# A change to a kernel

A Trainium2 kernel in raw Bass for eight cores. Each change is traced through the code before it is run; then its result is given, and at the end why.

## The inputs

From the reference program:

~~~python
D_MODEL = 1024
BATCH = 8
SEQ = 4096
DEPTH = 2
N_MIXERS = 2
N_POOL_LAYERS = (DEPTH + 1) // 2
N_ATTN_LAYERS = DEPTH // 2
POOL_WINDOWS = (2, 4, 8, 16)
N_POOL_GROUPS = len(POOL_WINDOWS)
POOL_GC = D_MODEL // N_POOL_GROUPS
HEAD_DIM = 64
N_HEADS = D_MODEL // HEAD_DIM
N_KV_HEADS = 4
N_GROUPS = N_HEADS // N_KV_HEADS
WINDOW = 128
BLOCK = 128
QKV_DIM = (N_HEADS + 2 * N_KV_HEADS) * HEAD_DIM
D_FF = 2816
CONV_W = 3
RMS_EPS = 1e-6
def setup_inputs(seed: int = 0) -> dict:
    key = jax.random.key(seed)
    ks = jax.random.split(key, 16)
    f32 = jnp.float32
    nrm = lambda k, shape, s: jax.random.normal(k, shape, f32) * s
    return {
        "x": nrm(ks[0], (BATCH, SEQ, D_MODEL), 1.0),
        "pool_w": nrm(ks[1], (N_POOL_LAYERS, N_POOL_GROUPS, POOL_GC, POOL_GC), POOL_GC ** -0.5),
        "pool_b": nrm(ks[2], (N_POOL_LAYERS, N_POOL_GROUPS, POOL_GC), 0.02),
        "pool_scale": 1.0 + nrm(ks[3], (N_POOL_LAYERS, D_MODEL), 0.05),
        "attn_w_qkv": nrm(ks[4], (N_ATTN_LAYERS, D_MODEL, QKV_DIM), D_MODEL ** -0.5),
        "attn_b_qkv": nrm(ks[5], (N_ATTN_LAYERS, QKV_DIM), 0.02),
        "attn_sinks": nrm(ks[6], (N_ATTN_LAYERS, N_HEADS), 0.5),
        "attn_w_o": nrm(ks[7], (N_ATTN_LAYERS, N_HEADS * HEAD_DIM, D_MODEL), (N_HEADS * HEAD_DIM) ** -0.5),
        "norm_mix": 1.0 + nrm(ks[8], (DEPTH, D_MODEL), 0.05),
        "norm_ffn": 1.0 + nrm(ks[9], (DEPTH, D_MODEL), 0.05),
        "ffn_w_in": nrm(ks[10], (DEPTH, D_MODEL, 2 * D_FF), D_MODEL ** -0.5),
        "ffn_conv_w": nrm(ks[11], (DEPTH, CONV_W, 2 * D_FF), CONV_W ** -0.5),
        "ffn_conv_b": nrm(ks[12], (DEPTH, 2 * D_FF), 0.02),
        "ffn_w_out": nrm(ks[13], (DEPTH, D_FF, D_MODEL), D_FF ** -0.5),
        "norm_f": 1.0 + nrm(ks[14], (D_MODEL,), 0.05),
    }
~~~

## The kernel

This version passes the check below. Parts that the changes do not touch are left out, as marked.

~~~python
import numpy as np
from contextlib import ExitStack
import concourse.bass as bass
import concourse.mybir as mybir
from concourse.bass_utils import run_bass_kernel_spmd
F32 = mybir.dt.float32
BF16 = mybir.dt.bfloat16
AF = mybir.ActivationFunctionType
ALU = mybir.AluOpType
D = 1024
KC = 8
T = 512
FF = 2816
FC = 22
NSLOT = 4
SLOTC = 4096
EPS = 1e-6
CASTC = 4096
HEADS = [h for cc in range(2) for i in range(4) for h in (8 * cc + i, 8 * cc + 4 + i)]
COLS = {}
_off = 2048
for _l in range(2):
# ... lines 23 to 33 left out
NW = _off
L1_OFF = COLS[("q", 1, 0)][0]
NPIECE0 = 19
P_G = 0
P_PB = 40
P_PS = 48
P_BQ = 56
P_BK = 64
P_SK = 68
P_CW = 76
P_CB = P_CW + 264
P_BV = P_CB + 88
P_IC = P_BV + 256
P_PBS = P_IC + 64
P_SE = P_PBS + 8
NP = P_SE + 8
def cw_col(l, tap, jj, ag):
    return P_CW + ((l * 3 + tap) * FC + jj) * 2 + ag
def cb_col(l, jj, ag):
    return P_CB + (l * FC + jj) * 2 + ag
def build(S):
    NT = S // T
    nc = bass.Bass("TRN2", target_bir_lowering=False)
    x_d = nc.dram_tensor("x", [NT, 128, KC * T], F32, kind="ExternalInput").ap()
    wall_d = nc.dram_tensor("wall", [128, NW], F32, kind="ExternalInput").ap()
    par_d = nc.dram_tensor("par", [128, NP], F32, kind="ExternalInput").ap()
    etab_d = nc.dram_tensor("etab", [128, 4096], F32, kind="ExternalInput").ap()
    out_d = nc.dram_tensor("out", [NT, 128, KC * T], F32, kind="ExternalOutput").ap()
    wbf_d = nc.dram_tensor("wbf", [128, NW], BF16).ap()
    h1_d = nc.dram_tensor("hmid", [NT, 128, KC * T], F32).ap()
    pe, act, dve, pool, sp = nc.tensor, nc.scalar, nc.vector, nc.gpsimd, nc.sync
    with ExitStack() as es:
        def sb(name, shape, dt):
            return es.enter_context(nc.sbuf_tensor(name, shape, dt))
        def sem(name):
            return es.enter_context(nc.semaphore(name))
# ... lines 70 to 76 left out
        hb = [sb(f"h{i}", [128, 8, 512], F32) for i in range(3)]
# ... lines 78 to 80 left out
        actb = sb("actb", [128, FC, 512], BF16)
# ... lines 82 to 84 left out
        TA = [sb(f"ta{i}", [128, 2, 512], F32) for i in range(4)]
        WIN = [[sb(f"win{s}{k}", [128, 2, 528], F32) for k in range(3)] for s in range(2)]
        PT = [WIN[1][1 + i].reshape([128, 1056])[:, 0:1024].bitcast(BF16).rearrange("p (s c) -> p s c", s=4) for i in range(2)]
        rsP, rsN, rsF = sb("rsP", [128, 512], F32), sb("rsN", [128, 512], F32), sb("rsF", [128, 512], F32)
        halo = sb("halo", [128, 8, 16], F32)
# ... lines 90 to 92 left out
        ps = [es.enter_context(nc.psum_tensor(f"ps{i}", [128, 512], F32)) for i in range(8)]
        l_par, l_etab, l_pw = sem("l_par"), sem("l_etab"), sem("l_pw")
        l_cast = sem("l_cast")
# ... lines 96 to 98 left out
        l_h = [sem(f"l_h{i}") for i in range(3)]
        st_h = [sem(f"st_h{i}") for i in range(3)]
# ... lines 101 to 108 left out
        v_add, v_p, v_ic, v_fx, v_hm, v_hn, v_mx = sem("v_add"), sem("v_p"), sem("v_ic"), sem("v_fx"), sem("v_hm"), sem("v_hn"), sem("v_mx")
        v_t1, v_t0, v_y, v_v, v_pt = sem("v_t1"), sem("v_t0"), sem("v_y"), sem("v_v"), sem("v_pt")
        v_o, v_ho, v_fin = sem("v_o"), sem("v_ho"), sem("v_fin")
        g_ini, g_corr, g_fix, g_act, g_pt = sem("g_ini"), sem("g_corr"), sem("g_fix"), sem("g_act"), sem("g_pt")
        g_add, g_fin = sem("g_add"), sem("g_fin")
        def pc(col):
            return par[:, col:col + 1]
        NF = 2 * NT
        NCAST = -(-(NW - L1_OFF) // CASTC)
        def attn_window(f):
            return NT - 1 <= f < NF - 1
# ... lines 120 to 129 left out
        def piece(kind, f, k):
            i = number[kind, f, k]
            s = i % NSLOT
            if i < NPIECE0:
                return s, l_c[s], 16 * (i // NSLOT + 1)
            return s, l_w[s], 16 * (i // NSLOT - (NPIECE0 - 1 - s) // NSLOT)
# ... lines 136 to 144 left out
        RS = {"P": rsP, "N": rsN, "F": rsF}
        GAIN = {("P", 0): 0, ("N", 0): 1, ("P", 1): 2, ("N", 1): 3, ("F", 1): 4}
        CH = (6, 7, 4, 5, 2, 3, 0, 1)
        SET = {3: 0, 2: 1, 1: 0, 0: 1}
        def units(m, u):
            return 4 * m + 4 - u
        def adds(m, u):
            if m == 0:
                return {2: 0, 1: 6}[u]
            return 10 + 20 * (m - 1) + {3: 0, 2: 8, 1: 14, 0: 18}[u]
        def y_bank(f, d):
            if attn_window(f):
                return (6, 7, 6, 7, 6, 7, 6, 5)[d]
            return (6, 5)[d % 2]
        Q_BANK = (6, 2, 3, 4, 5, 0, 1, 6)
        def scr(n):
            return WIN[0][(n % 6) // 2][:, n % 2, :]
        def dinv(c):
            return WIN[1][0][:, c % 2, 0:512]
        def sync_program():
            def load_h(f):
                if f >= 3:
                    sp.wait_ge(st_h[f % 3], 16 * (f // 3))
                if f >= NT:
                    g = f - NT
                    sp.wait_ge(st_h[g % 3], 16 * (g // 3 + 1))
                src = x_d[f] if f < NT else h1_d[f - NT]
                for half in range(2):
                    sp.dma_start(out=hb[f % 3][:, 4 * half:4 * half + 4, :],
                                 in_=src[:, 2048 * half:2048 * half + 2048]).then_inc(l_h[f % 3], 16)
            def store_h(f):
                if f < NT:
                    sp.wait_ge(v_y, 8 * f + 8)
                    sp.dma_start(out=h1_d[f], in_=hb[f % 3][:, :, :]).then_inc(st_h[f % 3], 16)
                else:
                    if f < NF - 1:
                        sp.wait_ge(g_fin, 8 * (f - NT) + 8)
                    else:
                        sp.wait_ge(v_fin, 8)
                    sp.dma_start(out=out_d[f - NT], in_=hb[f % 3][:, :, :]).then_inc(st_h[f % 3], 16)
            def piece_free(i):
                kind, f, k = order[i]
                if kind == "in":
                    sp.wait_ge(pe_u, 44 * f + 4 * k + 4)
                elif kind == "out":
                    sp.wait_ge(pe_y, 8 * f + k + 1)
                elif kind == "q":
                    sp.wait_ge(pe_q, 8 * (f - NT) + 4 * k + 4)
                elif kind == "kv":
                    sp.wait_ge(pe_v, 4 * (f - NT) + 4)
                else:
                    sp.wait_ge(pe_o, 8 * (f - NT) + 4 * k + 4)
            sp.dma_start(out=par[:, :], in_=par_d[:, :]).then_inc(l_par, 16)
            load_h(0)
            for i in range(NPIECE0):
                off, ncols = COLS[order[i][0], 0, order[i][2]]
                s = i % NSLOT
                sp.wait_ge(l_c[s], 16 * (i // NSLOT + 1))
                sp.dma_start(out=wbf_d[:, off:off + ncols], in_=wslot[s][:, 0:ncols]).then_inc(st_w[s], 16)
                if i == 1:
                    load_h(1)
                if i == 10:
                    load_h(2)
            for i in range(NPIECE0, len(order)):
                kind, f, k = order[i]
                if kind == "in" and f >= 1:
                    if f - 1 < NT:
                        if k == 4:
                            store_h(f - 1)
                        if k == 7 and f >= 1 and f + 2 < NF:
                            load_h(f + 2)
                    elif k == 9:
                        store_h(f - 1)
                if kind == "q" and k == 1 and f - 2 >= NT and f + 1 < NF:
                    load_h(f + 1)
                off, ncols = COLS[kind, 0 if f < NT else 1, k]
                s = i % NSLOT
                piece_free(i - NSLOT)
# ... lines 223 to 227 left out
                if f == NT:
                    sp.wait_ge(l_cast, 16 * NCAST)
                sp.dma_start(out=wslot[s][:, 0:ncols], in_=wbf_d[:, off:off + ncols]).then_inc(l_w[s], 16)
            store_h(NF - 1)
            for i in range(3):
                sp.wait_ge(st_h[i], 16 * len(range(i, NF, 3)))
        def tensor_program():
            def norm_mm(kind, f, c):
                i = norm_no[kind, f]
                pe.wait_ge(a_sq, 8 * i + c + 1)
                if c == 0:
                    if i > 0:
                        pe.wait_ge(a_ln, i)
                    if kind == "N" and attn_window(f - 1):
                        pe.wait_ge(v_y, 8 * (f - 1) + 6)
                pe.matmul(ps[7][:, :], ones_bf[:, :], sqb[(8 * i + c) % 3][:, :], start=(c == 0), stop=(c == 7)).then_inc(pe_nrm, 1)
            def in_projection(l, f):
                for j in range(11):
                    s, loaded, got = piece("in", f, j)
                    pe.wait_ge(loaded, got)
                    for sub in range(4):
                        ch = 4 * j + sub
                        k = 22 * f + ch // 2
                        if sub % 2 == 0 and ch >= 6:
                            pe.wait_ge(v_t0, 2 * (k - 3) + 2)
                        if ch == 4 and f > 0:
                            pe.wait_ge(v_y, 8 * f)
                        for kc in range(KC):
                            if ch == 0:
                                pe.wait_ge(v_hn, 8 * f + kc + 1)
                            mm = pe.matmul(ps[ch % 6][:, :], wslot[s][:, kc * 512 + sub * 128: kc * 512 + sub * 128 + 128],
                                           hn[:, kc, :], start=(kc == 0), stop=(kc == KC - 1))
                        mm.then_inc(pe_u, 1)
                        if f == 0 and ch in (1, 3, 5):
                            for c in {1: (0, 1, 2), 3: (3, 4, 5), 5: (6, 7)}[ch]:
                                norm_mm("P", 1, c)
                        if f > NT and ch in (1, 3):
                            norm_mm("F", f - 1, {1: 6, 3: 7}[ch])
            def out_projection(f, lo, hi):
                for n in range(lo, hi):
                    d, kc = divmod(n, FC)
                    b = y_bank(f, d)
                    s, loaded, got = piece("out", f, d)
                    if kc == 0:
                        pe.wait_ge(loaded, got)
                        if d == 0 and f > 0:
                            pe.wait_ge(v_y, 8 * f)
                        if d >= 2:
                            pe.wait_ge(v_y, 8 * f + d - 1)
                        if not attn_window(f):
                            if d == 1:
                                pe.wait_ge(v_t0, 44 * f + 42)
                        elif d == 0:
                            pe.wait_ge(a_q, 8 * (f + 1 - NT) + 8)
                        elif d == 1:
                            pe.wait_ge(a_ln, norm_no["N", f + 1])
                        elif d == 7:
                            pe.wait_ge(a_dl, 8 * (f + 1 - NT) + 8)
                    if d == 0:
                        pe.wait_ge(g_act, 22 * f + kc + 1)
                    mm = pe.matmul(ps[b][:, :], wslot[s][:, kc * 128:(kc + 1) * 128], actb[:, kc, :],
                                   start=(kc == 0), stop=(kc == FC - 1))
                    if kc == FC - 1:
                        mm.then_inc(pe_y, 1)
            def pool_mms(m, lo, hi):
                for j in range(lo, hi):
                    c = CH[j]
                    g = c // 2
                    if j == 0 and m > 0:
                        pe.wait_ge(v_t0, 44 * m)
                    if j >= 5:
                        pe.wait_ge(a_pe, 8 * m + j - 4)
                    pe.wait_ge(v_p, units(m, g))
                    if m == 0:
                        pe.wait_ge(v_fx, 8 - 2 * g)
                    for kc in range(2):
                        col = g * 512 + kc * 256 + (c % 2) * 128
                        mm = pe.matmul(ps[j % 5][:, :], poolw[:, col:col + 128], mx[:, 2 * g + kc, :],
                                       start=(kc == 0), stop=(kc == 1))
                    mm.then_inc(pe_pm, 1)
            def pool_window(f):
                m = f + 1
                out_projection(f, 0, 44)
                for c in range(4):
                    norm_mm("P", f + 2, c)
                pool_mms(m, 0, 2)
                for c in range(4, 8):
                    norm_mm("P", f + 2, c)
                pool_mms(m, 2, 4)
                out_projection(f, 44, 66)
                pool_mms(m, 4, 8)
                out_projection(f, 66, 88)
                for c in range(3):
                    norm_mm("N", m, c)
                out_projection(f, 88, 110)
                for c in range(3, 8):
                    norm_mm("N", m, c)
                out_projection(f, 110, 176)
            def scores(t, c, sp):
                n = 32 * t + 4 * c + 2 * sp
                if c == 0 and sp == 0:
                    pe.wait_ge(a_q, 8 * t + 8)
                    pe.wait_ge(a_k, 2 * t + 2)
                    pe.wait_ge(v_v, 4 * t + 4)
                else:
                    pe.wait_ge(a_ex, n)
                for slot in (2 * sp, 2 * sp + 1):
                    oc = 256 * (slot % 2)
                    if slot == 0:
                        parts = [(-1, 0, 128, 128), (3, 384, 128, 0)] if t > 0 else [(3, 384, 128, 0)]
                    else:
                        parts = [(slot - 1, (slot - 1) * 128, 256, 0)]
                    for (kb, qc, cols, o2) in parts:
                        kc0 = ((4 * t + kb) % 8) * 128
                        for hh in range(2):
                            mm = pe.matmul(ps[hh][:, oc + o2:oc + o2 + cols],
                                           kT[64 * hh:64 * hh + 64, c // 4, kc0:kc0 + 128],
                                           qT[64 * hh:64 * hh + 64, c, qc:qc + cols], start=True, stop=True)
                            if slot % 2 == 1:
                                mm.then_inc(pe_sc, 1)
            def pv(t, c):
                pt = PT[c % 2]
                for which in range(2):
                    bk = 2 + 2 * (c % 2) + which
                    if c >= 2:
                        if which == 0:
                            pe.wait_ge(v_o, 8 * t + c - 1)
                        else:
                            pe.wait_ge(a_dl, 8 * t + c - 1)
                    for qb in range(4):
                        terms = [(qb, 0)] if t == 0 and qb == 0 else [(qb - 1, 128), (qb, 0)]
                        mms = [(kb, po, hh) for (kb, po) in terms for hh in range(2)]
                        for mi, (kb, po, hh) in enumerate(mms):
                            kbi = 0 if kb in (-1, 3) else kb + 1
                            if which == 0:
                                pe.wait_ge(g_pt if hh == 0 else v_pt, 16 * t + 2 * c + kbi // 2 + 1)
                            vs = (4 * t + kb) % 5
                            g = 2 * (c // 4) + hh
                            if which == 0:
                                lhs = vpad[:, vs, g, 64:192] if hh == 0 else vpad[:, vs, g, 0:128]
                            else:
                                lhs = onespad[:, 64:192] if hh == 0 else onespad[:, 0:128]
                            mm = pe.matmul(ps[bk][:, qb * 128:(qb + 1) * 128], lhs,
                                           pt[:, kbi, hh * 256 + po: hh * 256 + po + 128],
                                           start=(mi == 0), stop=(mi == len(mms) - 1))
                    if which == 0:
                        mm.then_inc(pe_num, 1)
                    else:
                        mm.then_inc(pe_den, 1)
            def attention_window(f):
# ... lines 378 to 413 left out
                        norm_mm("P", f + 2, c)
                for sp in range(2):
                    scores(t, 0, sp)
                    out_projection(f, 6 * sp, 6 * sp + 6)
                for c in range(8):
                    if c + 1 < 8:
                        for sp in range(2):
                            scores(t, c + 1, sp)
                            n = 2 * c + 2 + sp
                            out_projection(f, 6 * n, 6 * n + 6)
                    else:
                        out_projection(f, 96, 132)
                    pv(t, c)
# ... lines 427 to 451 left out
            pe.wait_ge(v_ini, 6)
            pe.wait_ge(g_ini, 1)
            for c in range(8):
                norm_mm("P", 0, c)
            pe.wait_ge(l_pw, 16)
            for j in range(8):
                pool_mms(0, j, j + 1)
                if j >= 1:
                    norm_mm("N", 0, j - 1)
            norm_mm("N", 0, 7)
            for f in range(NF):
                in_projection(0 if f < NT else 1, f)
                if f + 1 < NT:
                    pool_window(f)
                elif f + 1 < NF:
                    attention_window(f)
                else:
                    for d in range(8):
                        out_projection(f, 22 * d, 22 * d + 22)
                        if d >= 1:
                            norm_mm("F", f, d - 1)
                    norm_mm("F", f, 7)
        def scalar_program():
            def square(kind, f, c, chunk):
                k = 8 * norm_no[kind, f] + c
                if k >= 3:
                    act.wait_ge(pe_nrm, k - 2)
                act.activation(out=sqb[k % 3][:, :], in_=hb[f % 3][:, chunk, :], func=AF.Square).then_inc(a_sq, 1)
            def rstd(kind, f):
                i = norm_no[kind, f]
                dst = RS[kind]
                act.wait_ge(pe_nrm, 8 * i + 8)
                if kind == "P" and f >= 1:
                    if f - 1 < NT:
                        act.wait_ge(v_sn, 8 * f)
                    else:
                        act.wait_ge(v_mx, 8 * (f - NT))
                if kind == "N" and f >= 1:
                    act.wait_ge(v_hn, 8 * f)
                if kind == "F" and f > NT:
                    act.wait_ge(g_fin, 8 * (f - NT))
                act.activation(out=dst[:, :], in_=ps[7][:, :], func=AF.Ln, bias=epst[:, 0:1], scale=1.0).then_inc(a_ln, 1)
                act.wait_ge(a_ln, i + 1)
                act.activation(out=dst[:, :], in_=dst[:, :], func=AF.Exp, scale=-0.5).then_inc(a_rs, 1)
# ... lines 496 to 500 left out
            def silu(f, jj):
                k = 22 * f + jj
                act.wait_ge(v_t0, 2 * k + 2)
                if f % NT > 0:
                    act.wait_ge(g_fix, fixes(f, jj))
                act.activation(out=TA[k % 4][:, 1, :], in_=TA[k % 4][:, 1, :], func=AF.Silu).then_inc(a_silu, 1)
            def in_projection(l, f):
                for jj in range(FC):
                    k = 22 * f + jj
                    if k >= 4:
                        act.wait_ge(g_act, k - 3)
                    for ag in range(2):
                        ch = 2 * jj + ag
                        act.wait_ge(pe_u, 44 * f + ch + 1)
                        act.activation(out=TA[k % 4][:, ag, :], in_=ps[ch % 6][:, :], func=AF.Identity,
                                       bias=pc(cb_col(l, jj, ag)), scale=pc(cw_col(l, 2, jj, ag))).then_inc(a_id, 1)
                        if f % NT < NT - 1:
                            if f % NT > 0 and jj == 0 and ag == 0:
                                act.wait_ge(g_corr, 4 * (f % NT + l * (NT - 1)))
                            act.copy(ulast[l][:, :, ch], ps[ch % 6][:, 510:512]).then_inc(a_cs, 1)
                    if jj > 0:
                        silu(f, jj - 1)
                    if f > NT and 2 <= jj < 10:
                        act.activation(out=hb[(f - 1) % 3][:, jj - 2, :], in_=hb[(f - 1) % 3][:, jj - 2, :], func=AF.Identity,
                                       scale=pc(P_G + 8 * GAIN["F", 1] + jj - 2)).then_inc(a_fg, 1)
                silu(f, FC - 1)
            def pool_out(m):
                for j in range(8):
                    c = CH[j]
                    act.wait_ge(pe_pm, 8 * m + j + 1)
                    if j >= 2:
                        act.wait_ge(v_hm, 8 * m + j - 1)
                    else:
                        act.wait_ge(v_p, units(m, 1))
                        if m == 0:
                            act.wait_ge(v_fx, 8)
                    act.activation(out=WIN[0][1][:, j % 2, 0:512], in_=ps[j % 5][:, :], func=AF.Identity,
                                   bias=pc(P_PBS + c), scale=pc(P_PS + c)).then_inc(a_pe, 1)
                    if j >= 1:
# ... lines 540 to 564 left out
            def attention_window(f):
                m = f + 1
                t = m - NT
                for c in range(8):
                    act.wait_ge(pe_q, 8 * t + c + 1)
                    act.activation(out=qT[:, c, :], in_=ps[Q_BANK[c]][:, :], func=AF.Identity, bias=pc(P_BQ + c)).then_inc(a_q, 1)
                kcol = ((4 * t) % 8) * 128
                for g in range(2):
                    act.wait_ge(pe_k, 2 * t + g + 1)
                    act.activation(out=kT[:, g, kcol:kcol + 512], in_=ps[2 + g][:, :], func=AF.Identity,
                                   bias=pc(P_BK + g)).then_inc(a_k, 1)
                if f + 2 < NF:
                    pre_norm(f + 2)
                exps(t, 0)
                for c in range(8):
                    if c + 1 < 8:
                        exps(t, c + 1)
                    den(t, c)
                for d in range(8):
                    act.wait_ge(v_ho, 8 * t + d + 1)
                    square("N", m, d, d)
                rstd("N", m)
                if f >= NT:
                    for d in range(8):
                        act.wait_ge(v_y, 8 * f + d + 1)
                        square("F", f, d, d)
                    rstd("F", f)
# ... lines 592 to 598 left out
            for f in range(NF):
# ... lines 600 to 605 left out
                else:
                    for d in range(8):
                        act.wait_ge(v_y, 8 * f + d + 1)
                        square("F", f, d, d)
                    rstd("F", f)
        def fixes(f, jj):
            return FC * (f - 1 - f // NT) + jj + 1
        def vector_program():
            def scaled(kind, f, c, dst, done):
                dve.wait_ge(a_rs, norm_no[kind, f] + 1)
                dve.scalar_tensor_tensor(out=dst, in0=hb[f % 3][:, c, :], scalar=pc(P_G + 8 * GAIN[kind, f // NT] + c),
                                         in1=RS[kind][:, :], op0=ALU.mult, op1=ALU.mult).then_inc(done, 1)
            def unit_in(m, u):
                X = WIN[SET[u]][0]
                if u < 2:
                    dve.wait_ge(v_p, units(m, u + 2))
                    if m == 0:
                        dve.wait_ge(v_fx, 8 - 2 * (u + 2))
                elif m > 0:
                    dve.wait_ge(v_p, units(m - 1, u - 2))
                    if m == 1:
                        dve.wait_ge(v_fx, 8 - 2 * (u - 2))
                if m > 0:
                    dve.wait_ge(v_hs, 4 * m - u)
                dve.tensor_copy(X[:, :, 0:16], halo[:, 2 * u:2 * u + 2, :]).then_inc(v_hp, 1)
                for i in range(2):
                    scaled("P", m, 2 * u + i, X[:, i, 16:528], v_sn)
                if m < NT - 1:
                    dve.wait_ge(v_sn, 8 * m + 8 - 2 * u)
                    dve.wait_ge(v_hp, 4 * m + 4 - u)
                    dve.tensor_copy(halo[:, 2 * u:2 * u + 2, :], X[:, :, 512:528]).then_inc(v_hs, 1)
            def unit_sums(u):
                w = WIN[SET[u]]
                na = {3: 0, 0: 8}[u]
                dve.wait_ge(v_sn, 8 - 2 * u)
                dve.wait_ge(v_hp, 4 - u)
                s0 = 0
                for lv in range(u + 1):
                    sh = 2 ** lv
                    src, dst = (w[0] if lv == 0 else w[1 + (lv - 1) % 2]), w[1 + lv % 2]
                    for i in range(2):
                        if lv > 0:
                            dve.wait_ge(v_add, na + 2 * (lv - 1) + i + 1)
                        dve.tensor_tensor(out=dst[:, i, s0 + sh:528], in0=src[:, i, s0 + sh:528], in1=src[:, i, s0:528 - sh],
                                          op=ALU.add).then_inc(v_add, 1)
                    s0 += sh
            def unit_out(m, u):
                w = WIN[SET[u]]
                S = w[1 + u % 2]
                if m == 0 and u in (3, 0):
                    dve.wait_ge(v_add, {3: 8, 0: 10}[u])
                else:
                    dve.wait_ge(g_add, adds(m, u) + 2 * (u + 1))
                if m > 0:
                    dve.wait_ge(pe_pm, 8 * m)
                dve.scalar_tensor_tensor(out=mx[:, 2 * u:2 * u + 2, :], in0=S[:, :, 16:528], scalar=1.0 / 2 ** (u + 1),
                                         in1=w[0][:, :, 16:528], op0=ALU.mult, op1=ALU.subtract).then_inc(v_p, 1)
                if m == 0:
                    tm = w[1 + (u + 1) % 2]
                    for i in range(2):
                        dve.tensor_tensor(out=tm[:, i, 0:16], in0=S[:, i, 16:32],
                                          in1=par[:, P_IC + u * 16:P_IC + u * 16 + 16], op=ALU.mult).then_inc(v_ic, 1)
                    dve.wait_ge(v_ic, 8 - 2 * u)
                    dve.wait_ge(v_p, 4 - u)
                    for i in range(2):
                        dve.tensor_tensor(out=mx[:, 2 * u + i, 0:16], in0=tm[:, i, 0:16], in1=w[0][:, i, 16:32],
                                          op=ALU.subtract).then_inc(v_fx, 1)
            def pool_add(m, j):
                c = CH[j]
                dve.wait_ge(a_pe, 8 * m + j + 1)
                dve.tensor_tensor(out=hb[m % 3][:, c, :], in0=WIN[0][1][:, j % 2, 0:512], in1=hb[m % 3][:, c, :],
                                  op=ALU.add).then_inc(v_hm, 1)
            def ffn_in(f, c):
                if c == 0:
                    dve.wait_ge(pe_u, 44 * f)
                scaled("N", f, c, hn[:, c, :], v_hn)
# ... lines 682 to 696 left out
            def ffn_add(f, d):
                dve.wait_ge(pe_y, 8 * f + d + 1)
                dve.tensor_tensor(out=hb[f % 3][:, d, :], in0=ps[y_bank(f, d)][:, :], in1=hb[f % 3][:, d, :],
                                  op=ALU.add).then_inc(v_y, 1)
            def pool_window(f):
                m = f + 1
                unit_out(m, 2)
                unit_in(m, 0)
                unit_out(m, 1)
                ffn_add(f, 0)
                unit_out(m, 0)
                ffn_add(f, 1)
                for j in range(4):
                    pool_add(m, j)
                ffn_add(f, 2)
                for j in range(4, 8):
                    pool_add(m, j)
                ffn_add(f, 3)
                ffn_add(f, 4)
                dve.wait_ge(v_hm, 8 * m + 8)
                for c in range(5):
                    ffn_in(m, c)
                ffn_add(f, 5)
                for c in range(5, 8):
                    ffn_in(m, c)
                ffn_add(f, 6)
                ffn_add(f, 7)
# ... lines 724 to 783 left out
                              in1=par[:, P_PS:P_PS + 8], op=ALU.mult).then_inc(v_ini, 1)
            dve.wait_ge(v_ini, 6)
            dve.wait_ge(g_ini, 1)
            unit_in(0, 3)
            unit_in(0, 2)
            unit_sums(3)
            unit_out(0, 3)
            unit_in(0, 1)
            unit_out(0, 2)
            unit_in(0, 0)
            unit_sums(0)
            unit_out(0, 1)
            unit_out(0, 0)
            for j in range(8):
                pool_add(0, j)
            dve.wait_ge(v_hm, 8)
# ... lines 800 to 831 left out
        def gpsimd_program():
# ... lines 833 to 858 left out
                pool.tensor_tensor(out=actb[:, jj, :], in0=TA[k % 4][:, 0, :], in1=TA[k % 4][:, 1, :],
                                   op=ALU.mult).then_inc(g_act, 1)
            def window_sum(m, u, lv, i):
                w = WIN[SET[u]]
                if lv == 0:
                    pool.wait_ge(v_sn, 8 * m + 7 - 2 * u + i)
                    pool.wait_ge(v_hp, 4 * m + 4 - u)
                    if u == 3:
                        pool.wait_ge(v_hm, 8 * m)
                else:
                    pool.wait_ge(g_add, adds(m, u) + 2 * (lv - 1) + i + 1)
                sh = 2 ** lv
                s0 = sh - 1
                src, dst = (w[0] if lv == 0 else w[1 + (lv - 1) % 2]), w[1 + lv % 2]
                pool.tensor_tensor(out=dst[:, i, s0 + sh:528], in0=src[:, i, s0 + sh:528], in1=src[:, i, s0:528 - sh],
                                   op=ALU.add).then_inc(g_add, 1)
            def final_scale(f, c):
                pool.wait_ge(a_fg, 8 * (f - NT) + c + 1)
                pool.wait_ge(a_rs, norm_no["F", f] + 1)
                pool.tensor_tensor(out=hb[f % 3][:, c, :], in0=hb[f % 3][:, c, :], in1=rsF[:, :], op=ALU.mult).then_inc(g_fin, 1)
            def cast_piece(i):
                off, ncols = COLS[order[i][0], 0, order[i][2]]
                s = i % NSLOT
                if i >= NSLOT:
                    pool.wait_ge(st_w[s], 16 * (i // NSLOT))
                    if i - NSLOT < 11:
                        pool.wait_ge(pe_u, 4 * (i - NSLOT) + 4)
                    else:
                        pool.wait_ge(pe_y, i - NSLOT - 10)
                pool.dma_start(out=wslot[s][:, 0:ncols], in_=wall_d[:, off:off + ncols]).then_inc(l_c[s], 16)
            CT = max(1, NT - 2)
            def cast_layer1(f, jj):
                mine = [i for i in range(NCAST) if 1 + i * CT // NCAST == f]
                for n, i in enumerate(mine):
                    if 2 + n * 20 // len(mine) == jj:
                        lo = L1_OFF + i * CASTC
                        hi = min(NW, lo + CASTC)
                        pool.dma_start(out=wbf_d[:, lo:hi], in_=wall_d[:, lo:hi]).then_inc(l_cast, 16)
            SUMS = [(u, lv, i) for u in (3, 2, 1) for lv in range(u + 1) for i in range(2)]
            def gates(l, f):
                if f % NT > 0:
                    first_columns(l, f)
                for jj in range(FC):
                    if jj > 0:
                        gate(l, f, jj - 1)
                    if f % NT > 0:
                        fix(l, f, jj)
                    if f + 1 < NT and 1 <= jj <= len(SUMS):
                        window_sum(f + 1, *SUMS[jj - 1])
                    if f > NT and 3 <= jj < 11:
                        final_scale(f - 1, jj - 3)
                    if f == 0 and jj % 2 == 1 and jj // 2 + NSLOT < NPIECE0:
                        cast_piece(jj // 2 + NSLOT)
                    if 1 <= f < NT:
                        cast_layer1(f, jj)
                gate(l, f, FC - 1)
# ... lines 915 to 928 left out
                        pool.tensor_tensor(out=PT[c % 2][:, 0, 0:128], in0=scr(n)[:, 0:128], in1=e[:, 0:128], op=ALU.mult)
                        pool.tensor_tensor(out=PT[c % 2][:, 1, 0:256], in0=scr(n)[:, 256:512], in1=e,
                                          op=ALU.mult).then_inc(g_pt, 1)
            pool.dma_start(out=poolw[:, :], in_=wall_d[:, 0:2048]).then_inc(l_pw, 16)
            for i in range(NSLOT):
                cast_piece(i)
            pool.memset(halo[:, :, :], 0.0).then_inc(g_ini, 1)
            for u in (2, 1):
                for lv in range(u + 1):
                    for i in range(2):
# ... lines 939 to 959 left out
def _wl(W):
    K, N = W.shape
    kc = K // 128
    return np.ascontiguousarray(W.reshape(kc, 128, N).transpose(1, 0, 2).reshape(128, kc * N))
def _fm(v, n):
    return np.ascontiguousarray(np.asarray(v, np.float32).reshape(n, 128).T)
# ... lines 966 to 982 left out
        win = np.asarray(ffn_w_in, f32)[l]
# ... lines 984 to 1034 left out
def lay(x):
    S = x.shape[0]
    return np.ascontiguousarray(x.reshape(S // T, T, KC, 128).transpose(0, 3, 2, 1).reshape(S // T, 128, KC * T))
def unlay(y):
    nt = y.shape[0]
    return np.ascontiguousarray(y.reshape(nt, 128, KC, T).transpose(0, 3, 2, 1).reshape(nt * T, D))
_CACHE = {}
def run(inputs, S):
    x = np.asarray(inputs["x"], np.float32)
    B = x.shape[0]
# ... lines 1045 to 1055 left out
def kernel(**inputs):
    out, _ = run(inputs, 4096)
    return out
~~~

## The check

Each version is built for the chip and then run in the instruction-level simulator with its race detector on. The run must end, and the outputs must be finite and agree with the reference within bounds. A version can fail by a data race, a semaphore race, a deadlock, NaN or inf, wrong values, a read of memory that it has not written, or a refusal by the build. The simulator fills memory that was never written with NaN and refuses most reads of bytes that still belong to an earlier tile.

## Change 1, to the kernel above

~~~diff
--- before.py
+++ after.py
@@ -146,7 +146,15 @@
         GAIN = {("P", 0): 0, ("N", 0): 1, ("P", 1): 2, ("N", 1): 3, ("F", 1): 4}
         CH = (6, 7, 4, 5, 2, 3, 0, 1)
         SET = {3: 0, 2: 1, 1: 0, 0: 1}
+        FIRST = [actb.reshape([128, FC * 512])[:, 2112 * k:2112 * k + 2112].bitcast(F32).rearrange("p (i t) -> p i t", i=2)
+                 for k in range(5)]
+        def win(m, u):
+            if m == 0 and u < 2:
+                return FIRST[0:3] if u == 1 else FIRST[3:5] + FIRST[3:4]
+            return WIN[SET[u]]
         def units(m, u):
+            if m == 0:
+                return {0: 1, 3: 2, 2: 3, 1: 4}[u]
             return 4 * m + 4 - u
         def adds(m, u):
             if m == 0:
@@ -162,26 +170,10 @@
         def dinv(c):
             return WIN[1][0][:, c % 2, 0:512]
         def sync_program():
-            def load_h(f):
-                if f >= 3:
-                    sp.wait_ge(st_h[f % 3], 16 * (f // 3))
-                if f >= NT:
-                    g = f - NT
-                    sp.wait_ge(st_h[g % 3], 16 * (g // 3 + 1))
-                src = x_d[f] if f < NT else h1_d[f - NT]
+            def load_x(f):
                 for half in range(2):
-                    sp.dma_start(out=hb[f % 3][:, 4 * half:4 * half + 4, :],
-                                 in_=src[:, 2048 * half:2048 * half + 2048]).then_inc(l_h[f % 3], 16)
-            def store_h(f):
-                if f < NT:
-                    sp.wait_ge(v_y, 8 * f + 8)
-                    sp.dma_start(out=h1_d[f], in_=hb[f % 3][:, :, :]).then_inc(st_h[f % 3], 16)
-                else:
-                    if f < NF - 1:
-                        sp.wait_ge(g_fin, 8 * (f - NT) + 8)
-                    else:
-                        sp.wait_ge(v_fin, 8)
-                    sp.dma_start(out=out_d[f - NT], in_=hb[f % 3][:, :, :]).then_inc(st_h[f % 3], 16)
+                    sp.dma_start(out=hb[f][:, 4 * half:4 * half + 4, :],
+                                 in_=x_d[f][:, 2048 * half:2048 * half + 2048]).then_inc(l_h[f], 16)
             def piece_free(i):
                 kind, f, k = order[i]
                 if kind == "in":
@@ -195,28 +187,15 @@
                 else:
                     sp.wait_ge(pe_o, 8 * (f - NT) + 4 * k + 4)
             sp.dma_start(out=par[:, :], in_=par_d[:, :]).then_inc(l_par, 16)
-            load_h(0)
+            for f in range(3):
+                load_x(f)
             for i in range(NPIECE0):
                 off, ncols = COLS[order[i][0], 0, order[i][2]]
                 s = i % NSLOT
                 sp.wait_ge(l_c[s], 16 * (i // NSLOT + 1))
                 sp.dma_start(out=wbf_d[:, off:off + ncols], in_=wslot[s][:, 0:ncols]).then_inc(st_w[s], 16)
-                if i == 1:
-                    load_h(1)
-                if i == 10:
-                    load_h(2)
             for i in range(NPIECE0, len(order)):
                 kind, f, k = order[i]
-                if kind == "in" and f >= 1:
-                    if f - 1 < NT:
-                        if k == 4:
-                            store_h(f - 1)
-                        if k == 7 and f >= 1 and f + 2 < NF:
-                            load_h(f + 2)
-                    elif k == 9:
-                        store_h(f - 1)
-                if kind == "q" and k == 1 and f - 2 >= NT and f + 1 < NF:
-                    load_h(f + 1)
                 off, ncols = COLS[kind, 0 if f < NT else 1, k]
                 s = i % NSLOT
                 piece_free(i - NSLOT)
@@ -228,7 +207,6 @@
                 if f == NT:
                     sp.wait_ge(l_cast, 16 * NCAST)
                 sp.dma_start(out=wslot[s][:, 0:ncols], in_=wbf_d[:, off:off + ncols]).then_inc(l_w[s], 16)
-            store_h(NF - 1)
             for i in range(3):
                 sp.wait_ge(st_h[i], 16 * len(range(i, NF, 3)))
         def tensor_program():
@@ -264,8 +242,11 @@
                         if f > NT and ch in (1, 3):
                             norm_mm("F", f - 1, {1: 6, 3: 7}[ch])
             def out_projection(f, lo, hi):
-                for n in range(lo, hi):
-                    d, kc = divmod(n, FC)
+                out_mms(f, [divmod(n, FC) for n in range(lo, hi)])
+            def out_first(f):
+                out_mms(f, [(d, kc) for (lo, hi) in ((0, 18), (18, FC)) for d in range(2) for kc in range(lo, hi)])
+            def out_mms(f, which):
+                for d, kc in which:
                     b = y_bank(f, d)
                     s, loaded, got = piece("out", f, d)
                     if kc == 0:
@@ -283,7 +264,7 @@
                             pe.wait_ge(a_ln, norm_no["N", f + 1])
                         elif d == 7:
                             pe.wait_ge(a_dl, 8 * (f + 1 - NT) + 8)
-                    if d == 0:
+                    if d < 2:
                         pe.wait_ge(g_act, 22 * f + kc + 1)
                     mm = pe.matmul(ps[b][:, :], wslot[s][:, kc * 128:(kc + 1) * 128], actb[:, kc, :],
                                    start=(kc == 0), stop=(kc == FC - 1))
@@ -299,7 +280,7 @@
                         pe.wait_ge(a_pe, 8 * m + j - 4)
                     pe.wait_ge(v_p, units(m, g))
                     if m == 0:
-                        pe.wait_ge(v_fx, 8 - 2 * g)
+                        pe.wait_ge(v_fx, 2 * units(0, g))
                     for kc in range(2):
                         col = g * 512 + kc * 256 + (c % 2) * 128
                         mm = pe.matmul(ps[j % 5][:, :], poolw[:, col:col + 128], mx[:, 2 * g + kc, :],
@@ -307,22 +288,17 @@
                     mm.then_inc(pe_pm, 1)
             def pool_window(f):
                 m = f + 1
-                out_projection(f, 0, 44)
-                for c in range(4):
+                out_first(f)
+                pool_mms(m, 0, 4)
+                for c in range(8):
                     norm_mm("P", f + 2, c)
-                pool_mms(m, 0, 2)
-                for c in range(4, 8):
-                    norm_mm("P", f + 2, c)
-                pool_mms(m, 2, 4)
-                out_projection(f, 44, 66)
+                    out_projection(f, 44 + 3 * c, 47 + 3 * c)
                 pool_mms(m, 4, 8)
-                out_projection(f, 66, 88)
-                for c in range(3):
+                out_projection(f, 68, 80)
+                for c in range(8):
                     norm_mm("N", m, c)
-                out_projection(f, 88, 110)
-                for c in range(3, 8):
-                    norm_mm("N", m, c)
-                out_projection(f, 110, 176)
+                    out_projection(f, 80 + 5 * c, 85 + 5 * c)
+                out_projection(f, 120, 176)
             def scores(t, c, sp):
                 n = 32 * t + 4 * c + 2 * sp
                 if c == 0 and sp == 0:
@@ -414,13 +390,13 @@
                         norm_mm("P", f + 2, c)
                 for sp in range(2):
                     scores(t, 0, sp)
-                    out_projection(f, 6 * sp, 6 * sp + 6)
+                    out_projection(f, *((0, 9), (9, 12))[sp])
                 for c in range(8):
                     if c + 1 < 8:
                         for sp in range(2):
                             scores(t, c + 1, sp)
-                            n = 2 * c + 2 + sp
-                            out_projection(f, 6 * n, 6 * n + 6)
+                            n = 12 * c + 12
+                            out_projection(f, *((n, n + 9), (n + 9, n + 12))[sp])
                     else:
                         out_projection(f, 96, 132)
                     pv(t, c)
@@ -454,11 +430,11 @@
             for c in range(8):
                 norm_mm("P", 0, c)
             pe.wait_ge(l_pw, 16)
-            for j in range(8):
-                pool_mms(0, j, j + 1)
-                if j >= 1:
-                    norm_mm("N", 0, j - 1)
-            norm_mm("N", 0, 7)
+            pool_mms(0, 0, 5)
+            for c in range(8):
+                norm_mm("N", 0, c)
+                if c < 3:
+                    pool_mms(0, 5 + c, 6 + c)
             for f in range(NF):
                 in_projection(0 if f < NT else 1, f)
                 if f + 1 < NT:
@@ -466,12 +442,33 @@
                 elif f + 1 < NF:
                     attention_window(f)
                 else:
-                    for d in range(8):
+                    out_first(f)
+                    for d in range(2, 8):
                         out_projection(f, 22 * d, 22 * d + 22)
-                        if d >= 1:
-                            norm_mm("F", f, d - 1)
+                        if d == 2:
+                            norm_mm("F", f, 0)
+                        norm_mm("F", f, d - 1)
                     norm_mm("F", f, 7)
         def scalar_program():
+            def load_h(f):
+                act.wait_ge(st_h[f % 3], 16 * (f // 3))
+                if f >= NT:
+                    g = f - NT
+                    act.wait_ge(st_h[g % 3], 16 * (g // 3 + 1))
+                src = x_d[f] if f < NT else h1_d[f - NT]
+                for half in range(2):
+                    act.dma_start(out=hb[f % 3][:, 4 * half:4 * half + 4, :],
+                                 in_=src[:, 2048 * half:2048 * half + 2048]).then_inc(l_h[f % 3], 16)
+            def store_h(f):
+                if f < NT:
+                    act.wait_ge(v_y, 8 * f + 8)
+                    act.dma_start(out=h1_d[f], in_=hb[f % 3][:, :, :]).then_inc(st_h[f % 3], 16)
+                else:
+                    if f < NF - 1:
+                        act.wait_ge(g_fin, 8 * (f - NT) + 8)
+                    else:
+                        act.wait_ge(v_fin, 8)
+                    act.dma_start(out=out_d[f - NT], in_=hb[f % 3][:, :, :]).then_inc(st_h[f % 3], 16)
             def square(kind, f, c, chunk):
                 k = 8 * norm_no[kind, f] + c
                 if k >= 3:
@@ -505,8 +502,13 @@
                     act.wait_ge(g_fix, fixes(f, jj))
                 act.activation(out=TA[k % 4][:, 1, :], in_=TA[k % 4][:, 1, :], func=AF.Silu).then_inc(a_silu, 1)
             def in_projection(l, f):
+                out_at, in_at = (1, 9) if f <= NT else (12, 20)
                 for jj in range(FC):
                     k = 22 * f + jj
+                    if f > 0 and jj == out_at:
+                        store_h(f - 1)
+                    if f > 0 and f + 2 < NF and jj == in_at:
+                        load_h(f + 2)
                     if k >= 4:
                         act.wait_ge(g_act, k - 3)
                     for ag in range(2):
@@ -530,10 +532,10 @@
                     act.wait_ge(pe_pm, 8 * m + j + 1)
                     if j >= 2:
                         act.wait_ge(v_hm, 8 * m + j - 1)
+                    elif m == 0:
+                        act.wait_ge(v_fx, 2 * units(0, 3))
                     else:
                         act.wait_ge(v_p, units(m, 1))
-                        if m == 0:
-                            act.wait_ge(v_fx, 8)
                     act.activation(out=WIN[0][1][:, j % 2, 0:512], in_=ps[j % 5][:, :], func=AF.Identity,
                                    bias=pc(P_PBS + c), scale=pc(P_PS + c)).then_inc(a_pe, 1)
                     if j >= 1:
@@ -608,6 +610,7 @@
                         act.wait_ge(v_y, 8 * f + d + 1)
                         square("F", f, d, d)
                     rstd("F", f)
+            store_h(NF - 1)
         def fixes(f, jj):
             return FC * (f - 1 - f // NT) + jj + 1
         def vector_program():
@@ -616,15 +619,12 @@
                 dve.scalar_tensor_tensor(out=dst, in0=hb[f % 3][:, c, :], scalar=pc(P_G + 8 * GAIN[kind, f // NT] + c),
                                          in1=RS[kind][:, :], op0=ALU.mult, op1=ALU.mult).then_inc(done, 1)
             def unit_in(m, u):
-                X = WIN[SET[u]][0]
-                if u < 2:
-                    dve.wait_ge(v_p, units(m, u + 2))
-                    if m == 0:
-                        dve.wait_ge(v_fx, 8 - 2 * (u + 2))
+                X = win(m, u)[0]
+                if m == 1 and u >= 2:
+                    dve.wait_ge(v_p, 4)
+                    dve.wait_ge(v_fx, 8)
                 elif m > 0:
-                    dve.wait_ge(v_p, units(m - 1, u - 2))
-                    if m == 1:
-                        dve.wait_ge(v_fx, 8 - 2 * (u - 2))
+                    dve.wait_ge(v_p, units(m, u + 2) if u < 2 else units(m - 1, u - 2))
                 if m > 0:
                     dve.wait_ge(v_hs, 4 * m - u)
                 dve.tensor_copy(X[:, :, 0:16], halo[:, 2 * u:2 * u + 2, :]).then_inc(v_hp, 1)
@@ -634,9 +634,9 @@
                     dve.wait_ge(v_sn, 8 * m + 8 - 2 * u)
                     dve.wait_ge(v_hp, 4 * m + 4 - u)
                     dve.tensor_copy(halo[:, 2 * u:2 * u + 2, :], X[:, :, 512:528]).then_inc(v_hs, 1)
-            def unit_sums(u):
-                w = WIN[SET[u]]
-                na = {3: 0, 0: 8}[u]
+            def unit_sums(m, u):
+                w = win(m, u)
+                na = {0: 0, 3: 2}[u]
                 dve.wait_ge(v_sn, 8 - 2 * u)
                 dve.wait_ge(v_hp, 4 - u)
                 s0 = 0
@@ -650,10 +650,10 @@
                                           op=ALU.add).then_inc(v_add, 1)
                     s0 += sh
             def unit_out(m, u):
-                w = WIN[SET[u]]
+                w = win(m, u)
                 S = w[1 + u % 2]
                 if m == 0 and u in (3, 0):
-                    dve.wait_ge(v_add, {3: 8, 0: 10}[u])
+                    dve.wait_ge(v_add, {0: 2, 3: 10}[u])
                 else:
                     dve.wait_ge(g_add, adds(m, u) + 2 * (u + 1))
                 if m > 0:
@@ -661,12 +661,12 @@
                 dve.scalar_tensor_tensor(out=mx[:, 2 * u:2 * u + 2, :], in0=S[:, :, 16:528], scalar=1.0 / 2 ** (u + 1),
                                          in1=w[0][:, :, 16:528], op0=ALU.mult, op1=ALU.subtract).then_inc(v_p, 1)
                 if m == 0:
-                    tm = w[1 + (u + 1) % 2]
+                    tm = w[1 + (u + 1) % 2] if u > 0 else WIN[1][1]
                     for i in range(2):
                         dve.tensor_tensor(out=tm[:, i, 0:16], in0=S[:, i, 16:32],
                                           in1=par[:, P_IC + u * 16:P_IC + u * 16 + 16], op=ALU.mult).then_inc(v_ic, 1)
-                    dve.wait_ge(v_ic, 8 - 2 * u)
-                    dve.wait_ge(v_p, 4 - u)
+                    dve.wait_ge(v_ic, 2 * units(0, u))
+                    dve.wait_ge(v_p, units(0, u))
                     for i in range(2):
                         dve.tensor_tensor(out=mx[:, 2 * u + i, 0:16], in0=tm[:, i, 0:16], in1=w[0][:, i, 16:32],
                                           op=ALU.subtract).then_inc(v_fx, 1)
@@ -714,10 +714,10 @@
                 ffn_add(f, 3)
                 ffn_add(f, 4)
                 dve.wait_ge(v_hm, 8 * m + 8)
-                for c in range(5):
+                for c in range(4):
                     ffn_in(m, c)
                 ffn_add(f, 5)
-                for c in range(5, 8):
+                for c in range(4, 8):
                     ffn_in(m, c)
                 ffn_add(f, 6)
                 ffn_add(f, 7)
@@ -784,16 +784,14 @@
                               in1=par[:, P_PS:P_PS + 8], op=ALU.mult).then_inc(v_ini, 1)
             dve.wait_ge(v_ini, 6)
             dve.wait_ge(g_ini, 1)
-            unit_in(0, 3)
-            unit_in(0, 2)
-            unit_sums(3)
+            for u in (3, 2, 1, 0):
+                unit_in(0, u)
+            unit_sums(0, 0)
+            unit_sums(0, 3)
+            unit_out(0, 0)
             unit_out(0, 3)
-            unit_in(0, 1)
             unit_out(0, 2)
-            unit_in(0, 0)
-            unit_sums(0)
             unit_out(0, 1)
-            unit_out(0, 0)
             for j in range(8):
                 pool_add(0, j)
             dve.wait_ge(v_hm, 8)
@@ -859,7 +857,7 @@
                 pool.tensor_tensor(out=actb[:, jj, :], in0=TA[k % 4][:, 0, :], in1=TA[k % 4][:, 1, :],
                                    op=ALU.mult).then_inc(g_act, 1)
             def window_sum(m, u, lv, i):
-                w = WIN[SET[u]]
+                w = win(m, u)
                 if lv == 0:
                     pool.wait_ge(v_sn, 8 * m + 7 - 2 * u + i)
                     pool.wait_ge(v_hp, 4 * m + 4 - u)
@@ -887,13 +885,16 @@
                         pool.wait_ge(pe_y, i - NSLOT - 10)
                 pool.dma_start(out=wslot[s][:, 0:ncols], in_=wall_d[:, off:off + ncols]).then_inc(l_c[s], 16)
             CT = max(1, NT - 2)
+            EARLY = 4
+            def cast_columns(i):
+                lo = L1_OFF + i * CASTC
+                hi = min(NW, lo + CASTC)
+                pool.dma_start(out=wbf_d[:, lo:hi], in_=wall_d[:, lo:hi]).then_inc(l_cast, 16)
             def cast_layer1(f, jj):
-                mine = [i for i in range(NCAST) if 1 + i * CT // NCAST == f]
+                mine = [i for i in range(EARLY, NCAST) if 1 + (i - EARLY) * CT // (NCAST - EARLY) == f]
                 for n, i in enumerate(mine):
                     if 2 + n * 20 // len(mine) == jj:
-                        lo = L1_OFF + i * CASTC
-                        hi = min(NW, lo + CASTC)
-                        pool.dma_start(out=wbf_d[:, lo:hi], in_=wall_d[:, lo:hi]).then_inc(l_cast, 16)
+                        cast_columns(i)
             SUMS = [(u, lv, i) for u in (3, 2, 1) for lv in range(u + 1) for i in range(2)]
             def gates(l, f):
                 if f % NT > 0:
@@ -929,10 +930,13 @@
                         pool.tensor_tensor(out=PT[c % 2][:, 0, 0:128], in0=scr(n)[:, 0:128], in1=e[:, 0:128], op=ALU.mult)
                         pool.tensor_tensor(out=PT[c % 2][:, 1, 0:256], in0=scr(n)[:, 256:512], in1=e,
                                           op=ALU.mult).then_inc(g_pt, 1)
+            pool.memset(halo[:, :, :], 0.0).then_inc(g_ini, 1)
+            pool.wait_ge(l_h[0], 32)
             pool.dma_start(out=poolw[:, :], in_=wall_d[:, 0:2048]).then_inc(l_pw, 16)
             for i in range(NSLOT):
                 cast_piece(i)
-            pool.memset(halo[:, :, :], 0.0).then_inc(g_ini, 1)
+            for i in range(EARLY):
+                cast_columns(i)
             for u in (2, 1):
                 for lv in range(u + 1):
                     for i in range(2):
~~~

### Trace

1. Hunks in order.
   - `FIRST`/`win`: five F32 views inside `actb`. Units 1 and 0 of window 0 move there, and `units(0, ·)` is renumbered 0:1, 3:2, 2:3, 1:4.
   - SP: `load_x(0..2)` goes up front. `load_h`/`store_h` leave SP (`l_h`, `st_h`).
   - PE: `out_first`/`out_mms` interleave d=0 and d=1. The `g_act` wait covers d<2. `pool_window`, attention slices, prologue and last window are re-ordered.
   - ACT: receives `load_h`/`store_h` and the changed `pool_out` wait.
   - DVE: `unit_in`, `unit_sums`, `unit_out` use `win`. `tm` for unit 0 becomes `WIN[1][1]`. The prologue order changes, and `ffn_in` is split 4/4.
   - Pool: `window_sum` uses `win`. The halo memset moves to the front, with a wait on `l_h[0]`. Four early casts are added.

2. Views. Each `FIRST[k]` takes 2112 bf16 columns, which is 1056 F32 = 2 x 528. The fifth ends at 10560, inside 22*512 = 11264. Starts are multiples of 4224 bytes, aligned for F32. Unit 1 holds F0, F1, F2. Unit 0 holds F3, F4, F3. Unit 0's single level reads F3 and writes F4, and `S = w[1]` is F4, so the repeated F3 does no harm there.

3. Could `gate(0, ...)` overwrite `FIRST` while DVE still reads it? The gates need `pe_u`, whose matmuls wait `v_hn`. `ffn_in` comes on DVE after `dve.wait_ge(v_hm, 8)`, and the pool adds depend on matmuls that waited `v_fx, 2 * units(0, g)`, up to 8. All units of window 0 are finished by then; closed.

4. Counters of window 0. DVE issues outs 0, 3, 2, 1, so `v_p` becomes 1, 2, 3, 4 and `v_fx` 2, 4, 6, 8, matching `units`. `v_add`: unit 0 makes 2, unit 3 makes 8 more. The waits `{0: 2, 3: 10}` and `na = {0: 0, 3: 2}` agree. On `g_add`, `adds(0, 2)` = 0 and `adds(0, 1)` = 6; unit 2 has 6 sums, unit 1 has 4, total 10, as the base of `adds` for m=1 says.

5. `tm` in `unit_out(0, 0)`: `tm = w[1 + (u + 1) % 2] if u > 0 else WIN[1][1]`. Who else uses `WIN[1][1]` in window 0? `SET[2]` = 1 and `win(0, 2)` returns `WIN[1]`, so w[1] of unit 2 is `WIN[1][1]`. Unit 2 is summed on Pool: its `unit_out` waits `g_add`, and the only printed incrementer of `g_add` is `window_sum`.
   - Level 0: sh=1, s0=0, writes `WIN[1][1][:, i, 1:528]`.
   - Level 1: sh=2, s0=1, reads `WIN[1][1][:, i, 1:528]` in two slices, writes `WIN[1][2]`.
   - Level 2: sh=4, s0=3, writes `WIN[1][1][:, i, 7:528]`, which is unit 2's `S`.
   DVE's `tm` writes and then reads `WIN[1][1][:, i, 0:16]`. Columns 1..15 overlap with level 0, 7..15 with level 2.

6. Does anything order the two engines? Pool's level 0 of unit 2 waits `v_sn` >= 3 + i and `v_hp` >= 2. Both are met by `unit_in(0, 3)` and `unit_in(0, 2)`, well before `unit_out(0, 0)`. Later levels wait only `g_add`. No Pool wait there names `v_ic`, `v_fx` or `v_p`. On the DVE side, `unit_out(0, 0)` waits `v_add` >= 2, then `v_ic` >= 2 and `v_p` >= 1, all DVE's own semaphores. The `g_add` >= 6 wait belongs to `unit_out(0, 2)`, which now comes after units 0 and 3.

7. Did the order before close it? There `unit_out(0, 0)` was last, behind `unit_out(0, 2)` with its `g_add` wait, and its `tm` was `WIN[1][2]`. Moving unit 0 to the front takes that wait away. The Trainium skill's overview says engines run in parallel and are ordered only by semaphores. Nothing joins these accesses, so they are unordered.

8. The middle of the Pool prologue is left out, but the header `for u in (2, 1)` and `adds(0, 2) = 0` put unit 2's sums there. What stands before is the memset, the `l_h[0]` wait and DMA starts; `cast_piece(0..3)` has no waits because `i >= NSLOT` is false. None of that depends on `unit_out(0, 0)`. The conflict also matters for values: `S` at column 16 sums X columns 9..16, through level-0 sums at 10, 12, 14 and 16, so a `tm` landing between levels 0 and 1 would spoil it.

9. Moved DMAs: for f=1, ACT's `store_h(0)` at jj=1 waits `v_y` >= 8, whose adds precede, and `load_h(3)` at jj=9 waits `st_h[0]` >= 16, which that store gives. For f=NT+1, `store_h(NT)` at jj=12 waits `g_fin` >= 8; `final_scale` runs at Pool jj 3..10, fed by `a_fg` at ACT jj 2..9 and gates through 9, whose silus are issued by ACT's jj=10. No cycle. The last store waits `v_fin` 8 after the loop.

10. PE order in `pool_window`. `out_first` completes pe_y 8f+1 and 8f+2. d=2 at n=44 waits `v_y` 8f+1, given by `ffn_add(f, 0)`. d=3 at n=66 waits 8f+2, given by `ffn_add(f, 1)`. d=5 at n=110 waits 8f+4: `ffn_add(f, 3)` follows the eight pool adds, whose matmuls are already issued. d=7 waits 8f+6, and `ffn_add(f, 5)` follows four `ffn_in`, which need norm N, finished before n=120. No cycle.

11. Prologue PE: `pool_mms(0, 0, 5)` fills banks 0..4. j=5 waits `a_pe` >= 1, which ACT gives after `pe_pm` 1. The N norms interleave with j=5..7 and their squares need earlier adds only. Attention slices (0,9),(9,12), then 12c+12 up to 96, cover every n once before 96..132.

12. Weighing: step 6 is met in the first window, before any output, and does not depend on data, since the detector needs only unordered overlapping accesses, at least one of them a write. Spoiled values would be a consequence of the same overlap. No build refusal or deadlock appeared earlier. The forecast is a data race on `WIN[1][1]` between DVE's `tm` for unit 0 and Pool's sums for unit 2.

Verdict before the run: it fails with a data race (chance of passing: 4 in 100).

### Result

The version failed with a data race.

~~~text
RaceCondition: Single-core race (core 0)
WRITE(win11) without proper synchronization with prior op READ(win11) which is Pool instruction #17, but this WRITE is only synchronized with Pool instructions through #5.
Prior Instruction I-806 :  PL TensorTensor out=[dt.float32@win12_set+3:[[1056, 128], [1, 525]]] in=[dt.float32@win11_set+3:[[1056, 128], [1, 525]], dt.float32@win11_set+1:[[1056, 128], [1, 525]]] op=AluOpType.add  update:S[g_add]++1
Current Instruction I-3749 : DVE TensorTensor out=[dt.float32@win11_set:[[1056, 128], [1, 16]]] in=[dt.float32@actb_set+4240:[[5632, 128], [1, 16]], dt.float32@par_s_set+684:[[764, 128], [1, 16]]] op=AluOpType.mult  update:S[v_ic]++1
~~~

## Trying a fix

Steps 5 and 6 found this fault. DVE I-3749 writes `tm` of unit 0 into win11 while reading actb+4240, the fifth view plus 16; Pool I-806 is unit 2's level 1 for i=0, reading win11+3 and win11+1. A repair needs `tm` storage outside both engines' live windows.

~~~diff
--- before.py
+++ after.py
@@ -149,4 +149,5 @@
         FIRST = [actb.reshape([128, FC * 512])[:, 2112 * k:2112 * k + 2112].bitcast(F32).rearrange("p (i t) -> p i t", i=2)
                  for k in range(5)]
+        TM0 = actb.reshape([128, FC * 512])[:, 10560:10624].bitcast(F32).rearrange("p (i t) -> p i t", i=2)
         def win(m, u):
             if m == 0 and u < 2:
@@ -662,5 +663,5 @@
                                          in1=w[0][:, :, 16:528], op0=ALU.mult, op1=ALU.subtract).then_inc(v_p, 1)
                 if m == 0:
-                    tm = w[1 + (u + 1) % 2] if u > 0 else WIN[1][1]
+                    tm = w[1 + (u + 1) % 2] if u > 0 else TM0
                     for i in range(2):
                         dve.tensor_tensor(out=tm[:, i, 0:16], in0=S[:, i, 16:32],
~~~

`TM0` takes bf16 columns 10560 to 10623 of `actb`, behind the fifth view and inside 11264, so it is 2 x 16 F32 and no window touches it. The existing `v_ic` wait orders its reads, and the `v_fx` chain holds back the later gates that overwrite it. The remaining risk is a second unordered access in the reordered prologue or in the moved DMAs, hidden because the first race stopped the run; the printed waits there appear to hold. Chance of passing: 84 in 100.

The patched version passed the check.

The pass confirms that moving unit 0's `tm` off `win11` removes the reported race, and that the simulated outputs stay within bounds; the patched version was not run on a chip. It cures the fault: it adds no wait, keeps the early unit 0 and its overlap with Pool's sums, and gives up only 64 spare bf16 columns of `actb` during window 0. Separate storage was one repair, not the only one: a DVE wait for `g_add` >= 6 ahead of unit 0's `tm` would also order the two engines, but it would hold unit 0 behind Pool's sums of unit 2. The moved DMAs and the PE order passed only as part of the whole.

## Why change 1 failed

The rule that decides the case is that overlapping accesses by two engines to shared scratch, at least one of them a write, must be ordered by semaphore waits; it comes from the Trainium skill's overview, by which engines run in parallel unless a semaphore joins them. Before the change, the `g_add` wait in `unit_out(0, 2)` stood ahead of unit 0's `tm` and protected it. A chip would be exposed too; wrong sums there depend on timing and were not run.

The trace in hindsight. Steps 5 to 7 decided it: the buffer shared with unit 2, the absent `g_add` wait, and the order that closed it before. Recounted and holding: `v_sn` 3 + i, `v_hp` 2, `v_ic` 2, `v_p` 1, `g_add` 6 for unit 2 and 10 in all, and the views' end at 10560 of 11264. Step 8 rested in part on left-out Pool lines; the message settles that doubt, since it shows a Pool sum from `win11` into `win12`. The spoiled values in step 8 were not seen, because the run stopped at the race. Step 3's chain from `v_fx` through `v_hn` and `pe_u` to the gates also covers `TM0`, whose columns lie in the same `actb`.

To carry over. When a unit of work is moved ahead of another and given new scratch, list every engine that still reads or writes that scratch and find the semaphore wait that orders them, checking whether the move left that wait behind a later call.
